# A change to a kernel

A Trainium2 kernel in Tile. Each change is traced through the code before it is run; then its result is given, and at the end why.

## The inputs

From the reference program:

~~~python
D_MODEL = 2048
BATCH = 1
SEQ = 256
DEPTH = 1
RET_HEADS = 8
RET_QK_DIM = 128
RET_V_DIM = 256
RET_CHUNK = 128
RET_ROPE_BASE = 10000.0
SWA_Q_HEADS = 32
SWA_KV_HEADS = 8
SWA_HEAD_DIM = 64
SWA_WINDOW = 128
SWA_BLOCK = 128
D_FF = 5632
NORM_EPS = 1e-6
NEG_INF = -1e30
RET_QK_W = RET_HEADS * RET_QK_DIM
RET_V_W = RET_HEADS * RET_V_DIM
SWA_Q_W = SWA_Q_HEADS * SWA_HEAD_DIM
SWA_KV_W = SWA_KV_HEADS * SWA_HEAD_DIM
IN_SIZES = [RET_QK_W, RET_QK_W, RET_V_W, RET_V_W, SWA_Q_W, SWA_KV_W, SWA_KV_W, D_MODEL, D_MODEL]
IN_WIDTH = sum(IN_SIZES)
IN_SPLITS = [int(v) for v in np.cumsum(IN_SIZES)[:-1]]
N_MOD = 9
kernel_name = 'hybrid_retention_swa_macaron_adaln'
_drawn_inputs = setup_inputs
def setup_inputs(seed: int = 0) -> dict:
    key = jax.random.key(seed)
    ks = jax.random.split(key, 18)
    f32 = jnp.float32
    D = D_MODEL
    def nrm(k, shape, scale):
        return jax.random.normal(k, shape, f32) * scale
    return {
        'x': nrm(ks[0], (BATCH, SEQ, D), 1.0),
        'c': nrm(ks[1], (BATCH, D), 1.0),
        'w_ada': nrm(ks[2], (DEPTH, D, N_MOD * D), 0.5 * D ** -0.5),
        'b_ada': nrm(ks[3], (DEPTH, N_MOD * D), 0.01),
        'norm_ffn1': 1.0 + nrm(ks[4], (DEPTH, D), 0.02),
        'w_ffn1_gu': nrm(ks[5], (DEPTH, D, 2 * D_FF), D ** -0.5),
        'w_ffn1_down': nrm(ks[6], (DEPTH, D_FF, D), D_FF ** -0.5),
        'norm_mix': 1.0 + nrm(ks[7], (DEPTH, D), 0.02),
        'w_in': nrm(ks[8], (DEPTH, D, IN_WIDTH), D ** -0.5),
        'w_ret_branch': nrm(ks[9], (DEPTH, RET_V_W, D), RET_V_W ** -0.5),
        'w_swa_branch': nrm(ks[10], (DEPTH, SWA_Q_W, D), SWA_Q_W ** -0.5),
        'w_out': nrm(ks[11], (DEPTH, D, D), D ** -0.5),
        'sinks': nrm(ks[12], (DEPTH, SWA_Q_HEADS), 1.0),
        'norm_ffn2': 1.0 + nrm(ks[13], (DEPTH, D), 0.02),
        'w_ffn2_gu': nrm(ks[14], (DEPTH, D, 2 * D_FF), D ** -0.5),
        'w_ffn2_down': nrm(ks[15], (DEPTH, D_FF, D), D_FF ** -0.5),
        'norm_final': 1.0 + nrm(ks[16], (D,), 0.02),
    }
def setup_inputs(seed=0):
    import zlib
    import numpy as np
    out = dict(_drawn_inputs(seed))
    spreads = {}
    factors = {'b_ada': 6.85,
     'norm_ffn1': 8.0,
     'norm_mix': 8.0,
     'sinks': 64.0,
     'norm_ffn2': 21.86,
     'norm_final': 8.57}
    for name, (base, spread) in spreads.items():
        noise = np.random.default_rng([zlib.crc32(name.encode()), seed]).standard_normal(out[name].shape)
        drawn = base * np.exp(spread * noise) if base else spread * noise
        out[name] = __import__('jax').numpy.asarray(drawn.astype(out[name].dtype))
    for name, factor in factors.items():
        out[name] = (out[name] * factor).astype(out[name].dtype)
    return out
~~~

## The kernel

This version passes the check below. Parts that the changes do not touch are left out, as marked.

~~~python
from contextlib import ExitStack
import numpy as np
import concourse.bass as bass
import concourse.tile as tile
from concourse import mybir
from concourse._compat import with_exitstack
F32 = mybir.dt.float32
F32R = mybir.dt.float32r
U16 = mybir.dt.uint16
AF = mybir.ActivationFunctionType
ALU = mybir.AluOpType
AX = mybir.AxisListType
PSUM = bass.MemoryType.PSUM
P = 128
S = 256
D = 2048
DFF = 5632
NT = S // P
KD = D // P
KF = DFF // P
CH = 512
KB = 4
EPS = 1e-6
RAWS = 4
EARLY = 8
RH, RDK, RDV = 8, 128, 256
QH, KVH, HD = 32, 8, 64
O_RQ, O_RK, O_RV, O_RG = 0, 1024, 2048, 4096
O_SQ, O_SK, O_SV, O_GR, O_GS = 6144, 8192, 8704, 9216, 11264
C_ID = 0
C_COS = C_ID + P
C_SIN = C_COS + NT * 64
C_MASK = C_SIN + NT * 64
C_DEC = C_MASK + 3 * P
C_END = C_DEC + RH * 2 * P
def constants():
# ... lines 37 to 44 left out
    before = np.where(i[None, :] > i[:, None], 0.0, -1e30).astype(f)
# ... lines 46 to 52 left out
    return np.ascontiguousarray(
        np.concatenate(
# ... lines 55 to 62 left out
            ],
            axis=1,
        ).astype(f)
    )
@with_exitstack
def layer_kernel(
# ... lines 69 to 73 left out
    b_ada,
    norm_ffn1,
    w_ffn1_gu,
    w_ffn1_down,
    norm_mix,
    w_in,
    w_ret_branch,
    w_swa_branch,
    w_out,
    sinks,
    norm_ffn2,
    w_ffn2_gu,
    w_ffn2_down,
    norm_final,
    consts,
    out,
):
    nc = tc.nc
    ctx.enter_context(tc.manual_schedule(engines={mybir.EngineType.SP}))
    b_ada = b_ada[0]
    one = ctx.enter_context(tc.tile_pool(name="one", bufs=1))
    raws = ctx.enter_context(tc.tile_pool(name="raws", bufs=RAWS))
    wsp = ctx.enter_context(tc.tile_pool(name="wsp", bufs=3))
    asp = ctx.enter_context(tc.tile_pool(name="asp", bufs=2))
    slots = ctx.enter_context(tc.tile_pool(name="slots", bufs=4))
    tmp = ctx.enter_context(tc.tile_pool(name="tmp", bufs=5))
    flat = ctx.enter_context(tc.tile_pool(name="flat", bufs=3))
    back = ctx.enter_context(tc.tile_pool(name="back", bufs=4))
    two = ctx.enter_context(tc.tile_pool(name="two", bufs=2))
    psa = ctx.enter_context(tc.tile_pool(name="psa", bufs=4, space=PSUM))
    psm = ctx.enter_context(tc.tile_pool(name="psm", bufs=2, space=PSUM))
    psd = ctx.enter_context(tc.tile_pool(name="psd", bufs=2, space=PSUM))
    uid = [0]
    def nm(s):
        uid[0] += 1
        return f"{s}_{uid[0]}"
    def acc_bank():
        return psa.tile([P, CH], F32, tag="acc", name=nm("pa"))
    def bank():
        return psm.tile([P, CH], F32, tag="ps", name=nm("ps"))
    def side_bank():
        return psd.tile([P, CH], F32, tag="pd", name=nm("pd"))
    def t512():
        return tmp.tile([P, CH], F32, tag="t512", name=nm("t"))
    def a512():
        return t512()
    def slot():
        return slots.tile([P, KD * S], F32, tag="slot", name=nm("slot"))
    def small(n, tag):
        return two.tile([P, n], F32, tag=tag, name=nm(tag))
    small_c = one.tile([P, C_DEC], F32, tag="small_c", name="small_c")
    ident = small_c[:, C_ID : C_ID + P]
    c_row = one.tile([P, D], F32, tag="row", name="c_row")[0:1, :]
    nc.sync.dma_start(c_row, c)
    b_rows = b_ada.rearrange("(k p) -> k p", p=P)
    rows = t512()
    def small_loads():
        nc.sync.dma_start(ident, consts[:, C_ID : C_ID + P])
        for i, src in enumerate((norm_ffn1, norm_mix, norm_ffn2)):
            nc.sync.dma_start(
                rows[i * KD : (i + 1) * KD, :P], src[0].rearrange("(k p) -> k p", p=P)
            )
        nc.sync.dma_start(rows[:, P : 2 * P], b_rows[:P])
        nc.sync.dma_start(rows[: 9 * KD - P, 2 * P : 3 * P], b_rows[P:])
    x_sb = one.tile([P, NT, D], F32, tag="x", name="x_sb")
    eps = one.tile([P, 1], F32, tag="eps", name="eps")
    nc.vector.memset(eps, EPS)
    ones = t512()[0:1, :P]
    nc.vector.memset(ones, 1.0)
    sink_b = one.tile([P, QH], F32, tag="sink", name="sink_b")
    cact = one.tile([P, D], F32, tag="cact", name="cact")
    for j in range(D // CH):
        pt = acc_bank()
        nc.tensor.matmul(pt, ones, c_row[:, j * CH : (j + 1) * CH], start=True, stop=True)
        nc.scalar.activation(cact[:, j * CH : (j + 1) * CH], pt, AF.Silu)
    gains = one.tile([P, 3, KD], F32, tag="gains", name="gains")
    bcols = one.tile([P, 9, KD], F32, tag="bcols", name="bcols")
    def columns_in():
        pt = bank()
        nc.tensor.transpose(pt[:, : 3 * KD], rows[: 3 * KD, :P], ident[: 3 * KD, : 3 * KD])
        nc.tensor.transpose(pt[:, P : 2 * P], rows[:, P : 2 * P], ident)
        nc.tensor.transpose(
            pt[:, 2 * P : P + 9 * KD],
            rows[: 9 * KD - P, 2 * P : 3 * P],
            ident[: 9 * KD - P, : 9 * KD - P],
        )
        nc.vector.tensor_copy(gains.rearrange("p g k -> p (g k)"), pt[:, : 3 * KD])
        nc.vector.tensor_copy(bcols.rearrange("p m k -> p (m k)"), pt[:, P : P + 9 * KD])
        for m in (1, 4, 7):
            nc.vector.tensor_scalar_add(bcols[:, m, :], bcols[:, m, :], 1.0)
    modc = one.tile([P, 9, KD], F32, tag="modc", name="modc")
    AQ = 4
    def ada_load(m, k, w, loads=1):
        src = w_ada[(m * KD + k) * P : (m * KD + k + 1) * P, :]
        for i in range(loads):
            at = slice(i * D // loads, (i + 1) * D // loads)
            nc.sync.dma_start(w[:, at], src[:, at])
    def ada_pass(k, w, sums, q, passes=AQ):
        at = slice(q * D // passes, (q + 1) * D // passes)
        nc.vector.tensor_tensor_reduce(
            out=w[:, at],
            in0=w[:, at],
            in1=cact[:, at],
            scale=1.0,
            scalar=0.0,
            op0=ALU.mult,
            op1=ALU.add,
            accum_out=sums[:, k, q : q + 1],
        )
    def ada_sums():
        return two.tile([P, KD, AQ], F32, tag="sums", name=nm("sums"))
    def ada_end(m, ks, sums, i=None, passes=AQ):
        dest = modc[:, m, ks]
        nc.vector.tensor_reduce(out=dest, in_=sums[:, ks, :passes], axis=AX.X, op=ALU.add)
        nc.vector.tensor_add(dest, dest, bcols[:, m, ks])
        if i is not None:
            nc.vector.tensor_mul(dest, dest, gains[:, i, ks])
    def raw_row():
        raw = raws.tile([P, KB, CH], F32, tag="raw", name=nm("raw"))
        return raw.rearrange("p k n -> p (k n)")
    def two_rows(both=None):
        both = slot() if both is None else both
        turn = [both[:, :D], both[:, D:]]
        def place():
            turn.append(turn.pop(0))
            return turn[-1]
        return place
    def conditioning(outputs, place, behind):
        tiles = [(m, k) for m, _, _ in outputs for k in range(KD)]
        held = {}
        step = 0
        for m, gain, row in outputs:
            sums = ada_sums()
            for k in range(KD):
                for q in range(AQ):
                    for i in range(step // AQ, min((step + pace["ahead"]) // AQ + 1, len(tiles))):
                        if i not in held:
                            held[i] = place()
                            ada_load(*tiles[i], held[i])
                    if behind is not None and step < 2 * AQ:
                        with tc.issue_after(behind.ins):
                            ada_pass(k, held[step // AQ], sums, q)
                    else:
                        ada_pass(k, held[step // AQ], sums, q)
                    step += 1
                    if k == KD - 1 and q == AQ - 1:
                        ada_end(m, slice(0, KD), sums, gain)
                        if row is not None:
                            gate_out(m, row)
                    yield
    def gate_out(m, row):
        ps = bank()
        nc.tensor.transpose(ps[:KD, :P], modc[:, m, :], ident)
        flat = t512()[:KD, :P]
        nc.scalar.mul(flat, ps[:KD, :P], row)
        nc.gpsimd.dma_start(gate_d[m // 3].rearrange("(k p) -> k p", p=P), flat)
    def gate_row():
        return one.tile([P, D], F32, tag="row", name=nm("row"))
    gate_d = [tc.dram_tile([D], F32, name=f"gate_d{i}") for i in range(3)]
    def gate_load(row, m):
        return nc.gpsimd.dma_start(row, gate_d[m // 3][None, :].broadcast_to([P, D]))
    pace = {"steps": iter(()), "rate": 0.0, "due": 0.0, "behind": None}
    def set_pace(outputs, halves, place, ahead):
        assert next(pace["steps"], None) is None
        pace["steps"] = conditioning(outputs, place, pace["behind"])
        pace["rate"] = len(outputs) * KD * AQ / halves
        pace["due"] = 0.0
        pace["ahead"] = ahead
    def tick():
        pace["due"] += pace["rate"]
        while pace["due"] >= 1.0:
            pace["due"] -= 1.0
            next(pace["steps"], None)
    turns = []
    def turn_step():
        for one_turn in list(turns):
            if next(one_turn, turns) is turns:
                turns.remove(one_turn)
    def soon(one_turn):
        next(one_turn)
        turns.append(one_turn)
    side = []
    def step():
        while side:
            try:
                next(side[0])
                break
            except StopIteration:
                side.pop(0)
    def load(w, kb, c0):
        raw = raws.tile([P, KB, CH], F32, tag="raw", name=nm("raw"))
        nc.sync.dma_start(raw, w[c0 // CH, :, kb * KB : (kb + 1) * KB, :])
        return raw
    def products(banks, ah, al, wh, wl, starts, ends, halves=range(NT)):
        n = ah.shape[1]
        for j in range(n):
# ... lines 270 to 281 left out
    def split(pool, tag, src, n, hi_engine="act"):
        k = src.shape[1]
        hi = pool.tile([P, 2, n], F32R, tag=tag + "h", name=nm(tag + "h"))[:, :k, :]
        lo = pool.tile([P, 2, n], F32R, tag=tag + "l", name=nm(tag + "l"))[:, :k, :]
        cast.append(nc.scalar.copy(hi, src).ins)
        del cast[:-1]
        low.append(nc.vector.tensor_sub(lo, src, hi.bitcast(F32)).ins)
        del low[:-1]
        return hi, lo
    cast, low, newest = [], [], []
    def pair_tile():
        return asp.tile([P, 2, CH], F32, tag="a", name=nm("a"))
    class Held:
        def __init__(self):
            self.hi = one.tile([P, KD, S], F32R, tag="hh", name=nm("hh"))
            self.lo = one.tile([P, KD, S], F32R, tag="hl", name=nm("hl"))
        def pair(self, k2):
            return self.hi[:, 2 * k2 : 2 * k2 + 2, :], self.lo[:, 2 * k2 : 2 * k2 + 2, :]
    class Whole:
        def __init__(self, tiles):
            self.tiles = tiles
        def pair(self, k2, home=None):
            t = self.tiles[k2 * 2 // KD]
            j = (2 * k2) % KD
            v = t.rearrange("p (k s) -> p k s", s=S)[:, j : j + 2, :]
            if home is None:
                both = pair_tile()
                home = [both[:, i].bitcast(F32R) for i in range(2)]
            hi, lo = (one_half.rearrange("p (k s) -> p k s", k=2) for one_half in home)
            nc.scalar.copy(hi, v)
            nc.vector.tensor_sub(lo, v, hi.bitcast(F32))
            return hi, lo
    def gemm_part(act, w, col0s, banks, kb, KT, ahead=None):
        pairs = [act.pair(kb * 2 + h) for h in range(2)]
        for i, c0 in enumerate(col0s):
# ... lines 317 to 327 left out
            turn_step()
    def gemm(act, w, col0s, KT=KD, ahead=None):
        banks = [[acc_bank() for _ in range(NT)] for _ in col0s]
        for kb in range(KT // KB):
            gemm_part(act, w, col0s, banks, kb, KT, None if kb else ahead)
            step()
        return banks
    def home_tile():
        return slots.tile([P, 2, KD * P], F32R, tag="slot", name=nm("home"))
    def views_of(home):
        return [home[:, i].rearrange("p (k n) -> p k n", n=CH) for i in range(2)]
    def home_views():
        return views_of(home_tile())
    def at_first_use(make):
        made = []
        def get():
            if not made:
                made.append(make())
            return made[0]
        return get
    def weight(w, kb, c0, home=None):
        raw = load(w, kb, c0)
        def part(h):
            src = raw[:, 2 * h : 2 * h + 2, :]
            if home is None:
                return split(wsp, "w", src, CH)
            hi, lo = (home[i][:, 2 * h : 2 * h + 2, :] for i in range(2))
            nc.scalar.copy(hi, src)
            nc.vector.tensor_sub(lo, src, hi.bitcast(F32))
            return hi, lo
        return part
    def weight_by_parts(w, kb, c0, home=None):
        raw = load(w, kb, c0)
        made = {}
        def high(h):
            if home is None:
                made[h] = [
                    wsp.tile([P, 2, CH], F32R, tag=tag, name=nm(tag)) for tag in ("wh", "wl")
                ]
            else:
                views = home()
                made[h] = [view[:, 2 * h : 2 * h + 2, :] for view in views]
            nc.scalar.copy(made[h][0], raw[:, 2 * h : 2 * h + 2, :])
        def low(h):
            hi, lo = made[h]
            pace["behind"] = nc.vector.tensor_sub(
                lo, raw[:, 2 * h : 2 * h + 2, :], hi.bitcast(F32)
            )
        return high, low, made
    def transpose_to(dest, src_of, n, ps=None):
        ps = ps or bank()
        for j in range(n):
            nc.tensor.transpose(ps[:, j * P : (j + 1) * P], src_of(j), ident)
        nc.any.tensor_copy(dest, ps[:, : n * P])
    def words(t):
        return t.bitcast(U16).rearrange("p (n i) -> p n i", i=2)
    def turn_by_dma(dest, src, pool=flat, tag="flat"):
        held = {}
        def apart():
            planes = pool.tile([P, CH], F32, tag=tag, name=nm("flat"))
            planes = planes.bitcast(U16).rearrange("p (i n) -> p i n", i=2)
            with tc.issue_after(cast[-1]):
                for i in range(2):
                    nc.scalar.copy(planes[:, i, :], words(src)[:, :, i])
            held["planes"] = planes
        def turn():
            turned = back.tile([P, 2, KB, P], U16, tag="back", name=nm("back"))
            nc.sync.dma_start_transpose(
                turned.rearrange("p i k n -> p (i k) n"),
                held["planes"].rearrange("p i n -> p (i n)"),
            )
            held["turned"] = turned
        into = dest.bitcast(U16).rearrange("p k (s i) -> p k s i", i=2)
        def together():
            with tc.issue_after(cast[-1]):
                for i in range(2):
                    nc.scalar.copy(into[:, :, :, i], held["turned"][:, i])
        return apart, turn, together
    def rsqrt(v, n):
        r = small(n, f"rs{n}")
        q = small(n, f"rq{n}")
        nc.scalar.activation(r, v, AF.Sqrt)
        nc.vector.reciprocal(r, r)
        nc.vector.tensor_mul(q, r, r)
        nc.vector.tensor_mul(q, q, v)
        nc.vector.tensor_scalar(
            out=q, in0=q, scalar1=-0.5, scalar2=1.5, op0=ALU.mult, op1=ALU.add
        )
        nc.vector.tensor_mul(r, r, q)
        return r
    def flat_tile():
        return flat.tile([P, CH], F32, tag="flat", name=nm("flat"))
    def square_sum(dest, src, unread=side_bank):
        nc.scalar.activation(unread(), src, AF.Square, accum_out=dest)
    def root_table():
        nc.scalar.activation(small(1, "root"), eps, AF.Abs_reciprocal_sqrt)
    def mean_of_three(ssq, t):
        b = small(1, "base")
        nc.vector.tensor_reduce(
            out=b, in_=ssq[:, t * 4 : t * 4 + 3], axis=AX.X, op=ALU.add
        )
        nc.vector.tensor_scalar(
            out=b, in0=b, scalar1=1.0 / D, scalar2=EPS, op0=ALU.mult, op1=ALU.add
        )
        return b
    HALF = -0.5
    class Root:
        def __init__(self, ssq, t):
            self.base = mean_of_three(ssq, t)
            self.last = ssq[:, t * 4 + 3 : t * 4 + 4]
            self.r, self.v, self.q = (small(1, tag) for tag in ("rs1", "var", "rq1"))
        def root(self):
            nc.scalar.activation(
                self.r, self.last, AF.Abs_reciprocal_sqrt, bias=self.base, scale=1.0 / D
            )
        def mean(self):
            nc.vector.tensor_scalar(
                out=self.v, in0=self.last, scalar1=1.0 / D, scalar2=self.base,
                op0=ALU.mult, op1=ALU.add,
            )
        def near(self):
            nc.vector.scalar_tensor_tensor(
                out=self.q, in0=self.v, scalar=self.r, in1=self.r, op0=ALU.mult, op1=ALU.mult
            )
        def nearer(self):
            nc.vector.scalar_tensor_tensor(
                out=self.r, in0=self.q, scalar=-3.0, in1=self.r, op0=ALU.add, op1=ALU.mult
            )
        def all(self):
            for piece in (self.root, self.mean, self.near, self.nearer):
                piece()
            return self.r
    def modulated(held, k, src, m_shift, act=False):
        h = t512()[:, :S]
        scale = modc[:, m_shift + 1, k : k + 1]
        shift = modc[:, m_shift, k : k + 1]
        if act:
            nc.scalar.activation(h, src, AF.Identity, bias=shift, scale=scale)
        else:
            nc.vector.tensor_scalar(
                out=h, in0=src, scalar1=scale, scalar2=shift, op0=ALU.mult, op1=ALU.add
            )
        nc.scalar.copy(held.hi[:, k, :], h)
        nc.vector.tensor_sub(held.lo[:, k, :], h, held.hi[:, k, :].bitcast(F32))
    def add_gated(bank, t, c0, gate, ssq):
        y = t512()
        xs = x_sb[:, t, c0 : c0 + CH]
        nc.vector.tensor_mul(y, bank, gate[:, c0 : c0 + CH])
        nc.vector.tensor_add(xs, xs, y)
        ci = c0 // CH
        square_sum(ssq[:, t * 4 + ci : t * 4 + ci + 1], xs)
    def later(work, then=None, quick=False):
        (a0, t0, m0), (a1, t1, m1) = work
        order = [a0, a1, None, None, None, t0, t1, None, m0]
        for f in order[:7] + order[7 + quick :]:
            yield
            if f is not None:
                f()
        m1()
        if then is not None:
            then()
    def later_by_pairs(work):
        for apart, _, _ in work:
            apart()
        for _ in range(5):
            yield
        for a in range(0, len(work), 2):
            for which in (1, 2):
                yield
                for parts in work[a : a + 2]:
                    parts[which]()
    def later_by_three(work):
        (a0, t0, m0), (a1, t1, m1), (a2, t2, m2), (a3, t3, m3) = work
        yield
        for fs in (
            (a0,), (a1,), (a2,), (), (t0, t1), (t2,), (a3,), (m0,), (m1,), (m2,), (), (t3,),
            (), (m3,),
        ):
            for f in fs:
                f()
            yield
    def later_at_once(work):
        for which, steps in enumerate((4, 1, 0)):
            for parts in work:
                parts[which]()
            for _ in range(steps):
                yield
    def swiglu_up(banks_g, banks_u, tiles, ci, parts=None, by_dma=False):
        k0 = ci * KB
        dest = tiles[k0 // KD].rearrange("p (k s) -> p k s", s=S)
        kk = k0 % KD
        work = []
        for t in range(NT):
            s = t512()
            g, u = banks_g[t], banks_u[t]
            if parts is not None:
                nc.vector.tensor_add(s, g, parts[0][t])
                nc.vector.tensor_add(parts[1][t], u, parts[1][t])
# ... lines 526 to 536 left out
        if work:
            turns.append(later(work))
    def ffn_up(held, w, tiles, first, bg=None, turned=(), ahead=None):
        for ci in range(first, DFF // CH):
            bg = bg or gemm(held, w, [ci * CH])[0]
            bu = gemm(held, w, [DFF + ci * CH], ahead=ahead)[0]
            swiglu_up(bg, bu, tiles, ci, by_dma=ci in turned)
            bg = ahead = None
    ORDERED = {mybir.EngineType.PE, mybir.EngineType.DVE, mybir.EngineType.Activation}
    def spare_of(held):
        return [
            t[:, KD // 2 :, :].rearrange("p (k a) s -> p k (a s)", a=2)
            for t in (held.hi, held.lo)
        ]
    def down_product(act, w, gate, KT, spare, before, after):
        ssq = small(NT * 4, "ssq")
        banks = gemm(act, w, [0, CH], KT=KT)
# ... lines 554 to 557 left out
        banks = [[acc_bank() for _ in range(NT)] for _ in c0s]
# ... lines 559 to 561 left out
        with tc.manual_schedule(engines=ORDERED):
# ... lines 563 to 565 left out
            def place(kb, h):
                if kb >= a:
                    halves = home[:, (kb - a) * 2 + h].rearrange("p (i n) -> p i n", i=2)
                    return [halves[:, i] for i in range(2)]
                if kb == a - 1:
                    return None
                return [back.tile([P, CH], F32R, tag="back", name=nm("back")) for _ in range(2)]
# ... lines 573 to 585 left out
            steps = [step for kb in (a - 2, a, a - 1, b) for step in late[kb]]
            def last(t, which):
                for kb, h, (wh, wl) in which:
                    products(
                        banks[1], *pairs[kb][h], wh, wl, kb + h == 0, kb == b and h == 1, [t]
                    )
# ... lines 592 to 597 left out
            def gated(t):
                y[t] = t512()
                nc.vector.tensor_mul(y[t], banks[1][t], gate[:, c0 : c0 + CH])
            def added(t):
                xs = x_sb[:, t, c0 : c0 + CH]
                nc.vector.tensor_add(xs, xs, y[t])
            def squared(t):
                square_sum(
                    ssq[:, t * 4 + 3 : t * 4 + 4], x_sb[:, t, c0 : c0 + CH], flat_tile
                )
# ... lines 608 to 612 left out
    ORDER = """
# ... lines 614 to 621 left out
    ON_ACT = (2, 3, 3, 3, 2, 3, 3, 3)
    def into_norm(m_shift, w, c0, c1):
        held = Held()
        banks = []
        ahead = {}
        parts = {}
        def before():
            wt = weight(w, 0, c0, home_views())
            for h in range(2):
                parts[0, h] = wt(h)
        def after(roots, adding, tail):
# ... lines 633 to 638 left out
            def norm(t, kb):
                xn[t, kb] = flat_tile()
                xs = x_sb[:, t, kb * CH : (kb + 1) * CH]
                nc.vector.tensor_scalar(
                    out=xn[t, kb], in0=xs, scalar1=roots[t].r, scalar2=HALF,
                    op0=ALU.mult, op1=ALU.mult,
                )
            def turn(t, kb):
                ps[t, kb] = bank(), side_bank()
                for j in range(KB):
                    js = slice(j * P, (j + 1) * P)
                    to = ps[t, kb][j >= ON_ACT[t * 4 + kb]]
                    nc.tensor.transpose(to[:, js], xn[t, kb][:, js], ident)
            def mods(t, kb, on_act):
                if (t, kb) not in hs:
                    hs[t, kb] = t512()
# ... lines 655 to 671 left out
            def of_held(t, kb):
                ks, ts = slice(kb * KB, (kb + 1) * KB), slice(t * P, (t + 1) * P)
                h4 = hs[t, kb].rearrange("p (k s) -> p k s", s=P)
                return h4, held.hi[:, ks, ts], held.lo[:, ks, ts]
            def high(t, kb):
                h4, hi, _ = of_held(t, kb)
                nc.scalar.copy(hi, h4)
            def low(t, kb):
                h4, hi, lo = of_held(t, kb)
                nc.vector.tensor_sub(lo, h4, hi.bitcast(F32))
            def head(t, kb, h):
                if not banks:
                    banks.extend(acc_bank() for _ in range(NT))
                k2 = kb * 2 + h
                products(
                    banks, *held.pair(k2), *parts[kb, h], k2 == 0, 2 * k2 + 2 == KD, [t]
                )
            whole = {"mul": gated, "add": added, "sq": squared, "tail": lambda i: tail[i]()}
            whole.update({"rs": lambda t: roots[t].root(), "v": lambda t: roots[t].mean()})
            whole.update({"q": lambda t: roots[t].near(), "r": lambda t: roots[t].nearer()})
            block = {"n": norm, "t": turn, "h": high, "l": low, "p": head}
            block["ma"] = lambda t, kb: mods(t, kb, True)
            block["md"] = lambda t, kb: mods(t, kb, False)
            for word in ORDER:
                name = word.rstrip("0123456789")
                if word[0] in "wx":
                    of, h, low_part = word[:-2], int(word[-2]), word[-1] == "d"
                    wide[of][low_part](h)
                    if low_part and of != "x":
                        parts[int(of[1]), h] = wide[of][2][h]
                elif name in whole:
                    whole[name](int(word[len(name) :]))
                else:
                    block[name](*map(int, word[len(name) :]))
            ahead.update(wide["x"][2])
        return held, banks, ahead, before, after
    gu, dn = w_ffn1_gu[0], w_ffn1_down[0]
    held = Held()
    part = [slot() for _ in range(3)]
    tiles = [slot(), part[0]]
    ring = [tiles[0][:, :D], tiles[0][:, D:]]
    beside = [pair_tile() for _ in range(2)]
    behind = [[back.tile([P, CH], F32, tag="back", name=nm("back")) for _ in range(NT)] for _ in range(2)]
    def part_of(n):
        if n < 2:
            return behind[n]
        if n >= 14:
            return [beside[n - 14][:, t, :] for t in range(NT)]
        at = ((n - 2) % 4) * NT * CH
        return [part[(n - 2) // 4][:, at + t * CH : at + (t + 1) * CH] for t in range(NT)]
    early = [ada_sums() for _ in range(2)]
    passes = 2
    rows_of = {}
    def place(m, k):
        if k < 1:
            rows_of[m, k] = raw_row()
        else:
            ring.append(ring.pop(0))
            rows_of[m, k] = ring[-1]
        ada_load(m, k, rows_of[m, k], 2 if k < 2 else 1)
    place(1, 0)
    for t in range(NT):
        nc.sync.dma_start(x_sb[:, t, :], x[0, t * P : (t + 1) * P, :])
    small_loads()
    place(0, 0)
    place(1, 1)
    place(0, 1)
    columns_in()
    def group(ks):
        for k in ks:
            for m in (1, 0):
                if (m, k) not in rows_of:
                    place(m, k)
                for q in range(passes):
                    ada_pass(k, rows_of[m, k], early[m], q, passes)
                if ks[0] == 0:
                    ada_end(m, slice(k, k + 1), early[m], 0 if m else None, passes)
                yield
        if ks[0] > 0:
            for m in (1, 0):
                ada_end(m, slice(ks[0], ks[-1] + 1), early[m], 0 if m else None, passes)
        for k in ks:
            ps = bank()
            for t in range(NT):
                xn = t512()[:, :P]
                nc.scalar.mul(xn, x_sb[:, t, k * P : (k + 1) * P], r[t])
                nc.tensor.transpose(ps[:, t * P : (t + 1) * P], xn, ident)
            modulated(held, k, ps[:, :S], 0, act=True)
    ssq = small(NT * 4, "ssq")
    for t in range(NT):
        for ci in range(4):
            square_sum(
                ssq[:, t * 4 + ci : t * 4 + ci + 1], x_sb[:, t, ci * CH : (ci + 1) * CH]
            )
    r = [Root(ssq, t).all() for t in range(NT)]
    for t in range(NT):
        nc.vector.tensor_scalar(out=r[t], in0=r[t], scalar1=HALF, scalar2=None, op0=ALU.mult)
    bounds = (0, 2, 6, 12, 16)
    groups = [range(a, b) for a, b in zip(bounds, bounds[1:])]
    banks, moved = {}, set()
    chunks = list(range(2 * EARLY))
    def load_blocks(n, ks):
        raw = raws.tile([P, KB, CH], F32, tag="raw", name=nm("raw"))
        c0 = (n % 2) * DFF + (n // 2) * CH
        nc.sync.dma_start(raw[:, : len(ks), :], gu[c0 // CH, :, ks[0] : ks[-1] + 1, :])
        return raw
    def visit(n, ks, ends, ticks=False):
        starts = n not in banks
        if starts:
            banks[n] = [acc_bank() for _ in range(NT)]
        raw_of = [(load_blocks(n, part), part) for part in (ks[:KB], ks[KB:]) if part]
        pieces = [
            (raw[:, a : a + 2, :], part[a : a + 2])
            for raw, part in raw_of
            for a in range(0, len(part), 2)
        ]
        for raw, part in pieces:
            a, b = part[0] - ks[0], part[-1] + 1 - ks[0]
            hl = slice(part[0], part[-1] + 1)
            wh, wl = split(wsp, "w", raw[:, : len(part), :], CH)
            products(
                banks[n],
                held.hi[:, hl, :],
                held.lo[:, hl, :],
                wh,
                wl,
                starts and a == 0,
                b == len(ks) and ends,
            )
            if ticks:
                tick()
    def to_parts(n):
        for p, b in zip(part_of(n), banks.pop(n)):
            if n in moved:
                nc.vector.tensor_add(p, p, b)
            else:
                nc.scalar.copy(p, b)
        moved.add(n)
    ROWS_FFN1 = [(2, None, 0.5), (4, 1, None), (3, None, None)]
    row_ring = []
    def place_row():
        return row_ring[0]() if row_ring else raw_row()
    for _ in group(groups[0]):
        pass
    for g, ks in enumerate(groups):
        final = g == len(groups) - 1
        if final:
            set_pace(ROWS_FFN1, 32 * 192 // 32, place_row, 1)
        order = chunks if (len(groups) - g) % 2 else chunks[::-1]
        coming = iter(()) if final else group(groups[g + 1])
        due = 0 if final else 2 * len(groups[g + 1])
        stay = () if final else order[-2:]
        for i, n in enumerate(order):
            visit(n, ks, n not in stay, final)
            if final:
                turn_step()
            last = len(order) - 2
            for _ in range((i + 1) * due // last - i * due // last if i < last else i == last):
                next(coming, None)
            if n in stay:
                continue
            if not final:
                to_parts(n)
            elif n % 2:
                swiglu_up(
                    banks.pop(n - 1),
                    banks.pop(n),
                    tiles,
                    n // 2,
                    (part_of(n - 1), part_of(n)),
# ... lines 842 to 847 left out
    pace["ahead"] = AQ
    ffn_up(held, gu, tiles, EARLY, turned=range(EARLY, DFF // CH))
    gate_in = gate_load(gate, 2)
    wi = w_in[0]
# ... lines 852 to 854 left out
    for t in range(NT):
        nc.gpsimd.dma_start(x_d[t], x_sb[:, t, :])
    soft = one.tile([P, NT * D], F32, tag="x", name="soft")
    planes_of = one.tile([P, D], F32, tag="row", name="planes_of")
    RATE_SOFT, RATE_AFTER = 0.25, 0.95
    row_ring.clear()
    set_pace([(7, 2, None), (6, None, None), (5, None, 1.0)], 192 / 0.95, place_row, 2)
    def rows_beside():
        for _ in range(7):
            yield
        row_ring.append(two_rows(one.tile([P, 2 * D], F32, tag="x", name="rows_x")))
        pace["ahead"] = AQ
    def in_chunk(c0):
        return gemm(held, wi, [c0])[0]
    with tc.issue_after(gate_in.ins):
        nc.gpsimd.dma_start(small_c[:, C_COS:], consts[:, C_COS:C_DEC])
        nc.gpsimd.dma_start(sink_b, sinks.broadcast_to([P, QH]))
    kvs = slot()
    skt = kvs[:, : KVH * S].rearrange("p (h s) -> p h s", h=KVH)
# ... lines 874 to 876 left out
    for t in range(NT):
        for g in range(2):
            kd = t512()
            nc.vector.tensor_copy(
                kd.rearrange("p (h a d) -> p h a d", h=4, a=2),
# ... lines 882 to 894 left out
    QUADS, HQ = QH // 4, 4
# ... lines 896 to 916 left out
        for ps, ns in ((late, slice(P, W3)), (early_q, slice(0, P))):
# ... lines 918 to 954 left out
    def quad_apart():
        with tc.issue_after(cast[-1]):
            for a in range(2):
                src = logits[:, 2 * a : 2 * a + 2, :].rearrange("p h n -> p (h n)")
                for i in range(2):
                    nc.scalar.copy(planes[:, a, i, :], words(src)[:, :, i])
    def quad_turn():
        turned = [pair_tile() for _ in range(2)]
        turned = [
            t.rearrange("p i n -> p (i n)").bitcast(U16)[:, : 4 * W3] for t in turned
        ]
        for a in range(2):
            nc.sync.dma_start_transpose(
                turned[a].rearrange("p (k n) -> p k n", n=P),
                planes[:, a].rearrange("p i n -> p (i n)"),
            )
        return turned
    def quad_together(turned):
        for a in range(2):
            into = turned_p[:, 2 * a : 2 * a + 2].rearrange("p h b q -> p (h b q)")
            with tc.issue_after(low[-1]):
                for i in range(2):
                    nc.vector.tensor_copy(
                        words(into)[:, :, i], turned[a][:, i * 2 * W3 : (i + 1) * 2 * W3]
                    )
# ... lines 980 to 994 left out
    def softmax_heads():
        turned = {}
        for at in range(4 * (QUADS + 1) + 2):
# ... lines 998 to 1006 left out
            if part == 3 and g >= 1:
                quad_together(turned.pop(g - 1))
                if g == QUADS:
                    dec.append(one.tile([P, D], F32, tag="row", name="dec"))
# ... lines 1011 to 1014 left out
    for ci in range(4):
# ... lines 1016 to 1021 left out
        def asking(ci=ci):
            asked.add(ci)
            if ci == 0:
                pace["rate"] = RATE_SOFT
                side.append(softmax_heads())
# ... lines 1027 to 1030 left out
        for ci in range(2):
# ... lines 1032 to 1061 left out
        ps = side_bank()
# ... lines 1063 to 1102 left out
    for ci in range(4):
# ... lines 1104 to 1107 left out
    def gates(p):
        sg = slot().rearrange("p (g i t n) -> p g i t n", g=2, i=2, t=NT)
        for g, off in ((0, O_GR), (1, O_GS)):
            for i in range(2):
                b = in_chunk(off + (2 * p + i) * CH)
                for t in range(NT):
                    nc.scalar.activation(sg[:, g, i, t, :], b[t], AF.Sigmoid)
        return sg
# ... lines 1116 to 1119 left out
    for ci in range(4):
# ... lines 1121 to 1154 left out
    x_sb = one.tile([P, NT, D], F32, tag="x", name="x_sb")
# ... lines 1156 to 1165 left out
    gf = one.tile([P, KD * S], F32, tag="hh", name="gf")[:, :D]
    spare = one.tile([P, 2, KD * P], F32R, tag="hl", name="spare")
    nc.gpsimd.dma_start(gf, norm_final[None, :].broadcast_to([P, D]))
    gate_load(gate, 8)
    def final(roots, adding, tail):
        for t in range(NT):
            o = [t512() for _ in range(4)]
            def scaled(ci):
                cs = slice(ci * CH, (ci + 1) * CH)
                if ci != 1:
                    nc.vector.tensor_mul(o[ci], x_sb[:, t, cs], gf[:, cs])
                else:
                    nc.vector.scalar_tensor_tensor(
                        out=o[ci], in0=x_sb[:, t, cs], scalar=HALF, in1=gf[:, cs],
                        op0=ALU.mult, op1=ALU.mult,
                    )
# ... lines 1182 to 1203 left out
_INS = [
# ... lines 1205 to 1222 left out
_BY_CHUNK = [
# ... lines 1224 to 1232 left out
_OUTS = [((1, S, D), "float32")]
def kernel(**inputs):
# ... lines 1235 to 1249 left out
    for name, v in given.items():
        a = _np.ascontiguousarray(v)
        arrays[f"in_{name}_dram"] = a
        args.append(
            nc.dram_tensor(
# ... lines 1255 to 1257 left out
    for i, (shape, dtype) in enumerate(_OUTS):
        dt = _mybir.dt.from_np(_np.dtype(dtype))
        args.append(nc.dram_tensor(f"out_{i}_dram", shape, dt, kind="ExternalOutput").ap())
# ... lines 1261 to 1266 left out
~~~

## The check

Each version is built for the chip and then run in the instruction-level simulator with its race detector on. The run must end, and the outputs must be finite and agree with the reference within bounds. A version can fail by a data race, a semaphore race, a deadlock, NaN or inf, wrong values, a read of memory that it has not written, or a refusal by the build. The simulator fills memory that was never written with NaN and refuses most reads of bytes that still belong to an earlier tile. Tile gives a tile its slot at its first write; tiles of one tag take their slots in the order in which the code first writes them, while other ready work may be reordered; a deadlock over slots is found when the kernel is built. The race detector takes semaphore waits and drains, with what follows from them, as order. Queue order serves between TensorE's matmuls and transposes, except in the row-tile case below; on another engine it does not order a compute instruction's write after an earlier compute instruction's read, whatever the distance. It also counts as data races, when nothing orders them, two engines on one PSUM bank and 32-partition quadrant, reads included; two matmuls from different row tiles of one tiling mode into one bank and quadrant; and two Pool instructions in which different Q7 cores both read or both write the same 16 partitions, the cores being counted from each operand's start partition. A wait on an engine's compute instruction covers its earlier compute instructions. Most reads of SBUF or PSUM bytes last written under another tensor's name are refused, padding included.

## Change 1, to the kernel above

~~~diff
--- before.py
+++ after.py
@@ -103,6 +103,7 @@
     psa = ctx.enter_context(tc.tile_pool(name="psa", bufs=4, space=PSUM))
     psm = ctx.enter_context(tc.tile_pool(name="psm", bufs=2, space=PSUM))
     psd = ctx.enter_context(tc.tile_pool(name="psd", bufs=2, space=PSUM))
+    HALF = -0.5
     uid = [0]
     def nm(s):
         uid[0] += 1
@@ -128,13 +129,14 @@
     b_rows = b_ada.rearrange("(k p) -> k p", p=P)
     rows = t512()
     def small_loads():
-        nc.sync.dma_start(ident, consts[:, C_ID : C_ID + P])
-        for i, src in enumerate((norm_ffn1, norm_mix, norm_ffn2)):
-            nc.sync.dma_start(
-                rows[i * KD : (i + 1) * KD, :P], src[0].rearrange("(k p) -> k p", p=P)
-            )
-        nc.sync.dma_start(rows[:, P : 2 * P], b_rows[:P])
-        nc.sync.dma_start(rows[: 9 * KD - P, 2 * P : 3 * P], b_rows[P:])
+        nc.scalar.dma_start(ident, consts[:, C_ID : C_ID + P])
+        nc.scalar.dma_start(rows[:, P : 2 * P], b_rows[:P])
+        nc.scalar.dma_start(rows[:KD, :P], norm_ffn1[0].rearrange("(k p) -> k p", p=P))
+        for i, src in enumerate((norm_mix, norm_ffn2)):
+            nc.gpsimd.dma_start(
+                rows[i * KD : (i + 1) * KD, 3 * P :], src[0].rearrange("(k p) -> k p", p=P)
+            )
+        nc.gpsimd.dma_start(rows[: 9 * KD - P, 2 * P : 3 * P], b_rows[P:])
     x_sb = one.tile([P, NT, D], F32, tag="x", name="x_sb")
     eps = one.tile([P, 1], F32, tag="eps", name="eps")
     nc.vector.memset(eps, EPS)
@@ -142,24 +144,27 @@
     nc.vector.memset(ones, 1.0)
     sink_b = one.tile([P, QH], F32, tag="sink", name="sink_b")
     cact = one.tile([P, D], F32, tag="cact", name="cact")
-    for j in range(D // CH):
+    def spread(j):
         pt = acc_bank()
         nc.tensor.matmul(pt, ones, c_row[:, j * CH : (j + 1) * CH], start=True, stop=True)
         nc.scalar.activation(cact[:, j * CH : (j + 1) * CH], pt, AF.Silu)
     gains = one.tile([P, 3, KD], F32, tag="gains", name="gains")
     bcols = one.tile([P, 9, KD], F32, tag="bcols", name="bcols")
-    def columns_in():
+    all_b = bcols.rearrange("p m k -> p (m k)")
+    def columns_first():
         pt = bank()
-        nc.tensor.transpose(pt[:, : 3 * KD], rows[: 3 * KD, :P], ident[: 3 * KD, : 3 * KD])
+        nc.tensor.transpose(pt[:, :KD], rows[:KD, :P], ident[:KD, :KD])
         nc.tensor.transpose(pt[:, P : 2 * P], rows[:, P : 2 * P], ident)
-        nc.tensor.transpose(
-            pt[:, 2 * P : P + 9 * KD],
-            rows[: 9 * KD - P, 2 * P : 3 * P],
-            ident[: 9 * KD - P, : 9 * KD - P],
-        )
-        nc.vector.tensor_copy(gains.rearrange("p g k -> p (g k)"), pt[:, : 3 * KD])
-        nc.vector.tensor_copy(bcols.rearrange("p m k -> p (m k)"), pt[:, P : P + 9 * KD])
-        for m in (1, 4, 7):
+        nc.scalar.mul(gains[:, 0, :], pt[:, :KD], HALF)
+        nc.scalar.copy(all_b[:, :P], pt[:, P : 2 * P])
+    def columns_rest():
+        pt = bank()
+        n, at = 2 * KD, 9 * KD - P
+        nc.tensor.transpose(pt[:, :n], rows[:n, 3 * P :], ident[:n, :n])
+        nc.tensor.transpose(pt[:, P : P + at], rows[:at, 2 * P : 3 * P], ident[:at, :at])
+        nc.vector.tensor_copy(gains[:, 1:, :].rearrange("p g k -> p (g k)"), pt[:, :n])
+        nc.vector.tensor_copy(all_b[:, P:], pt[:, P : P + at])
+        for m in (4, 7):
             nc.vector.tensor_scalar_add(bcols[:, m, :], bcols[:, m, :], 1.0)
     modc = one.tile([P, 9, KD], F32, tag="modc", name="modc")
     AQ = 4
@@ -184,8 +189,13 @@
         return two.tile([P, KD, AQ], F32, tag="sums", name=nm("sums"))
     def ada_end(m, ks, sums, i=None, passes=AQ):
         dest = modc[:, m, ks]
-        nc.vector.tensor_reduce(out=dest, in_=sums[:, ks, :passes], axis=AX.X, op=ALU.add)
-        nc.vector.tensor_add(dest, dest, bcols[:, m, ks])
+        if passes > 1:
+            nc.vector.tensor_reduce(
+                out=dest, in_=sums[:, ks, :passes], axis=AX.X, op=ALU.add
+            )
+            nc.vector.tensor_add(dest, dest, bcols[:, m, ks])
+        else:
+            nc.vector.tensor_add(dest, sums[:, ks, 0], bcols[:, m, ks])
         if i is not None:
             nc.vector.tensor_mul(dest, dest, gains[:, i, ks])
     def raw_row():
@@ -430,7 +440,6 @@
             out=b, in0=b, scalar1=1.0 / D, scalar2=EPS, op0=ALU.mult, op1=ALU.add
         )
         return b
-    HALF = -0.5
     class Root:
         def __init__(self, ssq, t):
             self.base = mean_of_three(ssq, t)
@@ -457,18 +466,15 @@
             for piece in (self.root, self.mean, self.near, self.nearer):
                 piece()
             return self.r
-    def modulated(held, k, src, m_shift, act=False):
-        h = t512()[:, :S]
-        scale = modc[:, m_shift + 1, k : k + 1]
-        shift = modc[:, m_shift, k : k + 1]
-        if act:
-            nc.scalar.activation(h, src, AF.Identity, bias=shift, scale=scale)
-        else:
-            nc.vector.tensor_scalar(
-                out=h, in0=src, scalar1=scale, scalar2=shift, op0=ALU.mult, op1=ALU.add
-            )
-        nc.scalar.copy(held.hi[:, k, :], h)
-        nc.vector.tensor_sub(held.lo[:, k, :], h, held.hi[:, k, :].bitcast(F32))
+    def modulated(h, k, src, m_shift):
+        nc.scalar.activation(
+            h, src, AF.Identity,
+            bias=modc[:, m_shift, k : k + 1], scale=modc[:, m_shift + 1, k : k + 1],
+        )
+    def parts_of_h(held, k, h):
+        h = h.rearrange("p (k s) -> p k s", s=S)
+        nc.scalar.copy(held.hi[:, k : k + 2, :], h)
+        nc.vector.tensor_sub(held.lo[:, k : k + 2, :], h, held.hi[:, k : k + 2, :].bitcast(F32))
     def add_gated(bank, t, c0, gate, ssq):
         y = t512()
         xs = x_sb[:, t, c0 : c0 + CH]
@@ -720,7 +726,6 @@
         at = ((n - 2) % 4) * NT * CH
         return [part[(n - 2) // 4][:, at + t * CH : at + (t + 1) * CH] for t in range(NT)]
     early = [ada_sums() for _ in range(2)]
-    passes = 2
     rows_of = {}
     def place(m, k):
         if k < 1:
@@ -729,46 +734,126 @@
             ring.append(ring.pop(0))
             rows_of[m, k] = ring[-1]
         ada_load(m, k, rows_of[m, k], 2 if k < 2 else 1)
-    place(1, 0)
+    firsts = (2 * EARLY - 1, 2 * EARLY - 2)
+    def first_tile(i, k):
+        n = firsts[i]
+        c0 = (n % 2) * DFF + (n // 2) * CH
+        at = 2 * i + k
+        nc.sync.dma_start(first_raw[:, at, :], gu[c0 // CH, :, k, :])
     for t in range(NT):
         nc.sync.dma_start(x_sb[:, t, :], x[0, t * P : (t + 1) * P, :])
     small_loads()
+    place(1, 0)
     place(0, 0)
+    first_raw = raws.tile([P, KB, CH], F32, tag="raw", name=nm("raw"))
+    for n in range(2):
+        first_tile(n, 0)
     place(1, 1)
     place(0, 1)
-    columns_in()
-    def group(ks):
-        for k in ks:
+    for n in range(2):
+        first_tile(n, 1)
+    ssq = small(NT * 4, "ssq")
+    r = small(NT, "rs2")
+    def square(t, ci, on_act):
+        dest = ssq[:, t * 4 + ci : t * 4 + ci + 1]
+        xs = x_sb[:, t, ci * CH : (ci + 1) * CH]
+        if on_act:
+            square_sum(dest, xs)
+            return
+        nc.vector.tensor_tensor_reduce(
+            out=flat_tile(), in0=xs, in1=xs, scale=1.0, scalar=0.0,
+            op0=ALU.mult, op1=ALU.add, accum_out=dest,
+        )
+    def turned_x(k0):
+        xn = [t512()[:, : 2 * P] for _ in range(NT)]
+        for t in range(NT):
+            nc.scalar.mul(xn[t], x_sb[:, t, k0 * P : (k0 + 2) * P], r[:, t : t + 1])
+        turned = [bank()[:, :S] for _ in range(2)]
+        for i in range(2):
+            for t in range(NT):
+                nc.tensor.transpose(
+                    turned[i][:, t * P : (t + 1) * P], xn[t][:, i * P : (i + 1) * P], ident
+                )
+        return turned
+    def group(ks, passes=2):
+        for k0 in ks[::2]:
+            for k in (k0, k0 + 1):
+                for m in (1, 0):
+                    if (m, k) not in rows_of:
+                        place(m, k)
+                    for q in range(passes):
+                        ada_pass(k, rows_of[m, k], early[m], q, passes)
+                    yield
             for m in (1, 0):
-                if (m, k) not in rows_of:
-                    place(m, k)
-                for q in range(passes):
-                    ada_pass(k, rows_of[m, k], early[m], q, passes)
-                if ks[0] == 0:
-                    ada_end(m, slice(k, k + 1), early[m], 0 if m else None, passes)
-                yield
-        if ks[0] > 0:
-            for m in (1, 0):
-                ada_end(m, slice(ks[0], ks[-1] + 1), early[m], 0 if m else None, passes)
-        for k in ks:
-            ps = bank()
+                ada_end(m, slice(k0, k0 + 2), early[m], 0 if m else None, passes)
+            h = t512()
+            for i, src in enumerate(turned_x(k0)):
+                modulated(h[:, i * S : (i + 1) * S], k0 + i, src, 0)
+            parts_of_h(held, k0, h)
+    banks, moved = {n: [acc_bank() for _ in range(NT)] for n in firsts}, set()
+    def end_of(m, k):
+        dest = modc[:, m, k : k + 1]
+        nc.vector.scalar_tensor_tensor(
+            out=dest, in0=early[m][:, k, 0:1], scalar=early[m][:, k, 1:2],
+            in1=bcols[:, m, k : k + 1], op0=ALU.add, op1=ALU.add,
+        )
+        if m:
+            nc.vector.tensor_mul(dest, dest, gains[:, 0, k : k + 1])
+    def whole_products(k, h):
+        for i, n in enumerate(firsts):
             for t in range(NT):
-                xn = t512()[:, :P]
-                nc.scalar.mul(xn, x_sb[:, t, k * P : (k + 1) * P], r[t])
-                nc.tensor.transpose(ps[:, t * P : (t + 1) * P], xn, ident)
-            modulated(held, k, ps[:, :S], 0, act=True)
-    ssq = small(NT * 4, "ssq")
-    for t in range(NT):
-        for ci in range(4):
-            square_sum(
-                ssq[:, t * 4 + ci : t * 4 + ci + 1], x_sb[:, t, ci * CH : (ci + 1) * CH]
-            )
-    r = [Root(ssq, t).all() for t in range(NT)]
-    for t in range(NT):
-        nc.vector.tensor_scalar(out=r[t], in0=r[t], scalar1=HALF, scalar2=None, op0=ALU.mult)
+                nc.tensor.matmul(
+                    banks[n][t], h[:, k * S + t * P : k * S + (t + 1) * P],
+                    first_raw[:, 2 * i + k, :], start=k == 0, stop=k == 1,
+                )
+    with tc.manual_schedule(engines=ORDERED):
+        spread(0)
+        spread(1)
+        square(0, 0, True)
+        spread(2)
+        for ci in (1, 2, 3):
+            square(0, ci, False)
+        square(1, 0, True)
+        spread(3)
+        square(1, 1, True)
+        columns_first()
+        for ci in (2, 3):
+            square(1, ci, False)
+        root_table()
+        ada_pass(0, rows_of[1, 0], early[1], 0, 2)
+        v, q = small(NT, "rvar"), small(NT, "rq2")
+        nc.vector.tensor_reduce(
+            out=v, in_=ssq.rearrange("p (t c) -> p t c", t=NT), axis=AX.X, op=ALU.add
+        )
+        nc.vector.tensor_scalar(
+            out=v, in0=v, scalar1=1.0 / D, scalar2=EPS, op0=ALU.mult, op1=ALU.add
+        )
+        nc.scalar.activation(r, v, AF.Abs_reciprocal_sqrt)
+        ada_pass(0, rows_of[1, 0], early[1], 1, 2)
+        nc.vector.tensor_mul(q, r, r)
+        nc.vector.tensor_mul(q, q, v)
+        nc.vector.scalar_tensor_tensor(
+            out=r, in0=q, scalar=-3.0, in1=r, op0=ALU.add, op1=ALU.mult
+        )
+        nc.vector.tensor_scalar_add(bcols[:, 1, :], bcols[:, 1, :], 1.0)
+        first_x = turned_x(0)
+        ada_pass(0, rows_of[0, 0], early[0], 0, 2)
+        end_of(1, 0)
+        ada_pass(0, rows_of[0, 0], early[0], 1, 2)
+        end_of(0, 0)
+        h = t512()
+        modulated(h[:, :S], 0, first_x[0], 0)
+        whole_products(0, h)
+        for m in (1, 0):
+            for i in range(2):
+                ada_pass(1, rows_of[m, 1], early[m], i, 2)
+            end_of(m, 1)
+        modulated(h[:, S:], 1, first_x[1], 0)
+        parts_of_h(held, 0, h)
+        whole_products(1, h)
+    columns_rest()
     bounds = (0, 2, 6, 12, 16)
     groups = [range(a, b) for a, b in zip(bounds, bounds[1:])]
-    banks, moved = {}, set()
     chunks = list(range(2 * EARLY))
     def load_blocks(n, ks):
         raw = raws.tile([P, KB, CH], F32, tag="raw", name=nm("raw"))
@@ -811,22 +896,28 @@
     row_ring = []
     def place_row():
         return row_ring[0]() if row_ring else raw_row()
-    for _ in group(groups[0]):
-        pass
     for g, ks in enumerate(groups):
         final = g == len(groups) - 1
         if final:
             set_pace(ROWS_FFN1, 32 * 192 // 32, place_row, 1)
         order = chunks if (len(groups) - g) % 2 else chunks[::-1]
-        coming = iter(()) if final else group(groups[g + 1])
+        coming = iter(()) if final else group(groups[g + 1], 1 if g == 0 else 2)
         due = 0 if final else 2 * len(groups[g + 1])
         stay = () if final else order[-2:]
         for i, n in enumerate(order):
+            if g == 0 and n in firsts:
+                to_parts(n)
+                continue
             visit(n, ks, n not in stay, final)
             if final:
                 turn_step()
             last = len(order) - 2
-            for _ in range((i + 1) * due // last - i * due // last if i < last else i == last):
+            if g == 0:
+                by = [min(due, -(-j * due // 12)) for j in (i - 2, i - 1)]
+                by = by[1] - by[0]
+            else:
+                by = (i + 1) * due // last - i * due // last if i < last else i == last
+            for _ in range(by + (g == 0 and i == last)):
                 next(coming, None)
             if n in stay:
                 continue
~~~

### Trace

1. The hunks in order.
 - `HALF` moves to the top.
 - `small_loads` moves from the SP queue to the ACT and Pool queues, and two gains go to columns 384..511 of `rows`.
 - `spread(j)` wraps the c broadcast.
 - `columns_in` becomes `columns_first` and `columns_rest` (tag `ps`).
 - `ada_end` gains a one-pass form.
 - `modulated` is reduced, and `parts_of_h` writes two k at once.
 - The start has new SP loads into `first_raw` (tag `raw`), squares on two engines, `turned_x`, an ordered block, and fp32 `whole_products` into `banks[15]` and `banks[14]`.
 - Loop 0 only moves those two chunks to parts, and the tick schedule changes.

2. Are all transposed bytes of `rows` written? `norm_ffn1` fills rows 0..15 of columns 0..127. `b_rows[:P]` fills 128 rows of 128..255. `b_rows[P:]` fills 16 rows of 256..383. The two other norms fill rows 0..31 of 384..511. The transposes read `rows[:16, :P]`, `rows[:, P:2P]`, `rows[:32, 3P:]` and `rows[:16, 2P:3P]`, exactly these. Identity slices match: 16, 128, 32, 16.

3. Do `gains` and `bcols` become whole? `all_b[:, :P]` covers m=0..7 and `all_b[:, P:]` the 16 columns of m=8. `gains[:, 1:, :]` has 32 columns, equal to `n = 2*KD`. The +1 falls on m=1 inside the ordered block, before `end_of(1, 0)`, and on 4 and 7 in `columns_rest`, before `conditioning` uses them. m=7 lies at columns 112..127, already written by `columns_first`.

4. Is the sign and factor of the norm still right? `(q - 3) * r` with q near 1 gives -2/rms. The removed code multiplied r by `HALF`; now `nc.scalar.mul(gains[:, 0, :], pt[:, :KD], HALF)` folds -0.5 into the gain, which is applied to m=1 both by `end_of` and by `ada_end(..., 0 if m else None)`. The shift m=0 has no gain. The factors cancel in `scale * src`. v includes EPS once, before the root, and q = r·r·v uses the same v.

5. Is `ssq` complete? Token tile 0: ci 0 on ACT, 1,2,3 on DVE. Tile 1: ci 0,1 on ACT, 2,3 on DVE. All eight columns are written, and the reduce over c yields [P,2]. DVE's two SBUF inputs are the same slice, so they start in one quadrant; the hang that the Trainium skill's VectorE page ties to inputs in different quadrants is not met. The DVE outputs go to `flat_tile()`, three slots, never read.

6. Slots of `t512` (five). First writes: `ones`, `rows`, `xn[0]`, `xn[1]`, `h`. That is five, with `rows` alive until `columns_rest`. Is a sixth wanted earlier? The next first write is the `turned_x` of `group(groups[1])`, after four ticks and after `columns_rest` in code order. By then the transposes have released slots, so no cycle appears.

7. PSUM slots. Tag `acc` (four): four `spread` tiles, each released by its Silu, then the four of `firsts`, whose slots come at first write in `whole_products`. Chunk 13 then needs two, and `to_parts(15)` and `to_parts(14)` precede it in code. Tag `ps` (two): `columns_first`, `turned[0]`, `turned[1]`, `columns_rest`; the first is released by ACT before `turned[1]` needs its slot, and the last waits for `modulated` of `first_x[0]`. Tag `pd`: three square tiles over two slots, all on ACT. Nothing blocks.

8. Can the ordered queues block each other? ACT: Silus, squares, column copies, root table, r, xn muls, `modulated`, `parts_of_h`. Does any of these need a DVE item placed behind an item that waits for ACT later? r needs v, and DVE's v follows only squares and `ada_pass(0, rows_of[1, 0], ...)`, which needs all four Silus, ahead on ACT. DVE's next halves need r, which ACT issues after v. PE's `columns_first` needs only DMAs. PE's `whole_products(0, h)` needs `modulated`, which needs both `end_of`; these need `bcols` and, for m=1, `gains` from ACT, earlier. The queues advance.

9. `raw` slots (four): rows (1,0), rows (0,0), `first_raw`, then chunk 13's load; chunk 12's load waits for row (1,0) to be freed by passes already in code. k=1 rows use the ring halves, and `place(1, 2)` overwrites one after its `ada_pass`, a tracked dependence.

10. `first_tile`: n=15 gives c0 = 5632+3584 = 9216, block 18; n=14 gives 3584, block 7. Positions 2i+k fill 0..3, all four. `whole_products` reads `2 * i + k` with lhsT `h[:, k*256 + t*128 ...]`, a [128,128] fp32 slice, against [128,512] into one bank each. `start` at k=0 and `stop` at k=1: each group owns its bank, so the `first_mm` clear over a whole bank named by the Trainium skill's PSUM page touches no other group. h half 0 is written before k=0 and half 1 before k=1.

11. Two transposes in one bank: `columns_first` has K=16 then 128, and `columns_rest` has K=32 then 16, all starting at partition 0. Different row tiles of one mode would race; K=32 and K=16 both sit in the row tile at 0, and 16 against 128 differ in size, not in offset within a mode. Columns are disjoint.

12. Loop g=0: order 15,14,13,...,0, stay (1,0). i=0,1 move the banks and continue. `to_parts` copies, since neither is in `moved`, and adds them to it. `by` with due 8: i=2 gives ceil(8/12) - 0 = 1; i=7 gives 4-4 = 0; i=13 gives 8-8 = 0; the sum is 8. i=14 adds the one for `i == last`, and i=15 gives 0. The generator has 4·2 = 8 yields, so the ninth `next` completes the last pair before g=1. In g=1 chunks 0 and 1 continue their kept banks. Chunks 14 and 15, new again in g=1, are later added to their parts.

13. One-pass sums: `ada_pass` with passes=1 covers 0..2047 into column 0, and `ada_end` reads `sums[:, ks, 0]`, [P,2] against `bcols[:, m, ks]`. Groups 2 and 3 use two columns. Every group starts and ends even, so `ks[::2]` pairs cover all k.

14. Names: `ORDERED`, `root_table` and `square_sum` are defined before the block. `mods` in `into_norm` is partly left out, so whether an unseen line uses the old `modulated` cannot be settled here. The tiles of tags `rs2`, `rvar`, `rq2` hold 8 bytes per partition each; any growth is small.

15. Weighing: no fault was found. The riskiest new access is the unsplit `whole_products` read of `h` and `first_raw` into banks kept until loop 0; it is closed by the six-line `to_parts` branch `if g == 0 and n in firsts` and the complete writes in `first_tile` and both `modulated` calls. The next risk is the five-slot `t512` count, which closes exactly. The version is expected to pass.

Verdict before the run: it passes the check (chance of passing: 86 in 100).

### Result

The version passed the check.

## Why change 1 passed

A near version read memory that it had not written, or went out of bounds:

~~~text
RuntimeError: Attempt to read data for sbuf tensor hh_3_112 (id: 17) accessed memory that's uninitialized
~~~

From that version to this one:

~~~diff
--- before.py
+++ after.py
@@ -914,5 +914,5 @@
             last = len(order) - 2
             if g == 0:
-                by = [min(due, -(-(j - 1) * due // 12)) for j in (i, i + 1)]
+                by = [min(due, -(-j * due // 12)) for j in (i - 2, i - 1)]
                 by = by[1] - by[0]
             else:
~~~

The easiest place to break is the new count of `next(coming, None)` calls in the first trip over the chunks. For g = 0, `group(groups[1], 1)` covers k = 2..5. It yields 8 times, so only a ninth `next` runs the last `ada_end`, `turned_x` and `parts_of_h` for k = 4 and 5.

The branch `if g == 0 and n in firsts` leaves trips i = 0 and 1 by `continue`, before any call. The passing line counts from i = 2: `(i - 2, i - 1)` starts at 0 and reaches 8 by i = 13. Then `(g == 0 and i == last)` adds one at i = 14, making nine.

The near line's values run ceil((i - 1)·8/12) to ceil(i·8/12). Trip i = 1 is due one call, and `continue` drops it. Trips 2 to 13 give 7 and i = 14 gives one, so eight calls in all. The generator then stops at its last yield, and `held.hi[:, 4:6, :]` is not written. At g = 1, `visit` multiplies by those columns. The message, a read of `hh_3_112` as uninitialized, fits this; it does not print the columns, so k = 4 and 5 are likely. The rule, that most reads of bytes not yet written are refused, comes from the check and the message; the counts come from the code.

On a chip. No chip run of this version is shown, and a pass in the simulator leaves that open.

The trace in hindsight. Step 12 decided it: it summed the calls to 8, added the one at `i == last`, and found the ninth that completes the last pair. Step 15 ranked the `whole_products` read and the `t512` slots as riskiest instead of this count.

Step 8 is false in "which needs all four Silus": that pass is q = 0 of 2, columns 0..1023, so it needs those of `spread(0)` and `spread(1)`. Its "DVE's next halves need r" is false too: the next half, `ada_pass(0, rows_of[1, 0], early[1], 1, 2)`, does not read `r`; the `tensor_mul(q, r, r)` after it does. Step 15 is false in "six-line `to_parts` branch": the branch has three lines.

Step 14 left `mods` open as partly left out; the pass settles that nothing breaks there in the simulator.

To carry over. When a loop that drives a generator gains an early `continue`, recount the `next` calls on the trips that remain against the yields plus one, since the code after the last yield writes data that the next trip reads.
